# A change to a kernel

A Trainium2 kernel in raw Bass. Each change is traced through the code before it is run; then its result is given, and at the end why.

## The inputs

From the reference program:

~~~python
D_MODEL = 1024
BATCH = 1
SEQ = 512
DEPTH = 2
GRID_W = 64
CTX_LEN = 256
HEAD_DIM = 64
D_MIX = D_MODEL
D_MLSTM = D_MIX // 2
D_NA = D_MIX - D_MLSTM
H_MLSTM = D_MLSTM // HEAD_DIM
H_NA = D_NA // HEAD_DIM
N_GATE = 4 * H_MLSTM
D_IN = 4 * D_MLSTM + 3 * D_NA + N_GATE
MLSTM_CHUNK = 64
NA_ROWS_MAX = 8
NA_COLS = 16
D_FF = 4 * D_MODEL
N_MOD = 6
ROPE_BASE = 10000.0
EPS = 1e-6
F_BIAS_LO = 3.0
F_BIAS_HI = 6.0
N_A_LAYERS = DEPTH // 2
N_B_LAYERS = DEPTH - N_A_LAYERS
LRU_WIDTH = D_MODEL
LRU_BLOCKS = 8
LRU_BLOCK_W = LRU_WIDTH // LRU_BLOCKS
CONV_WIDTH = 4
LRU_C = 8.0
HEAD_DIM_2 = 128
Q_HEADS = D_MODEL // HEAD_DIM_2
KV_HEADS = 2
Q_PER_KV = Q_HEADS // KV_HEADS
DILATION_GROUPS = ((128, 1), (512, 4), (2048, 16))
N_GROUPS = len(DILATION_GROUPS)
ATT_BLOCK = 128
ROPE_DIM = HEAD_DIM_2 // 4
ROPE_THETA = 500000.0
FFN_HIDDEN = -(-8 * D_MODEL // (3 * 256)) * 256
NEG_INF = -1e30
_drawn_inputs = setup_inputs
def setup_inputs(seed=0):
    out = dict(first_inputs(seed))
    for name, value in second_inputs(seed + 1).items():
        if name != "x":
            out[name + "_2"] = value
    return out
def setup_inputs(seed=0):
    import zlib
    import numpy as np
    out = dict(_drawn_inputs(seed))
    spreads = {}
    factors = {'norm1_g': 4.801,
     'mlstm_norm_g': 8.0,
     'rpb': 8.0,
     'norm2_g': 3.442,
     'a_gate_a_b_2': 8.0,
     'a_gate_x_b_2': 8.0,
     'kv_norm_2': 5.385,
     'k_norm_2': 8.0,
     'b_norm_2': 8.0,
     'b_q_norm_2': 8.0,
     'b_ffn_norm_2': 7.402}
    for name, (base, spread) in spreads.items():
        noise = np.random.default_rng([zlib.crc32(name.encode()), seed]).standard_normal(out[name].shape)
        drawn = base * np.exp(spread * noise) if base else spread * noise
        out[name] = jnp.asarray(drawn.astype(out[name].dtype))
    for name, factor in factors.items():
        out[name] = (out[name] * factor).astype(out[name].dtype)
    return out
~~~

## The kernel

This version passes the check below. Parts that the changes do not touch are left out, as marked.

~~~python
from contextlib import ExitStack
from dataclasses import dataclass
import numpy as np
import concourse.bass as bass
from concourse import mybir
F32 = mybir.dt.float32
I32 = mybir.dt.int32
ALU = mybir.AluOpType
ACT = mybir.ActivationFunctionType
AX_X = mybir.AxisListType.X
P = 128
D = 1024
DT = D // P
SEQ, CTX = 512, 256
TOK = CTX + SEQ
CT, XT, TT = CTX // P, SEQ // P, TOK // P
DEPTH = 2
HD = 64
# ... lines 19 to 21 left out
ROWS, COLS, WIN = 8, 64, 16
NREL, CREL = 2 * ROWS - 1, 2 * WIN - 1
EPS = 1e-6
# ... lines 25 to 28 left out
DIL = 4
# ... lines 30 to 41 left out
    at = 0
# ... lines 43 to 57 left out
class Stage:
# ... lines 59 to 80 left out
    def last(self, kind, g):
# ... lines 82 to 86 left out
YA, SW0 = Stage("y", False, 108, 72, 4, 0, 0, -1, 2, 5), Stage("gated", False, 112, 76, 5, 32, 40, -1, 2, 6)
# ... lines 88 to 110 left out
def build(nc, xin, wall, wada, cvec, wgate, wlru, vec, bgate, con, mask2, rpb, pos, out, negd):
    with ExitStack() as ctx:
# ... lines 113 to 118 left out
        X_ = sb("X", DT * TOK)
        H_ = sb("H", DT * TOK)
        ring = sb("ring", RING * SLOT)
        B_ = sb("big", 24832)
        S_ = sb("scratch", 4864)
        con_s = sb("con", NCON)
        ones = sb("ones", 32)
# ... lines 126 to 137 left out
        small = sb("small", 512)
        rstd_s = sb("rstd_s", SEQ)
        num_b = sb("num_b", TT * HD)
        pos_s = sb("pos_s", SEQ, I32)
        eps_t = sb("eps_t", 1)
        psum = ctx.enter_context(nc.psum_tensor("psum", [P, 8 * 512], F32))
        X = X_[:].rearrange("p (k t) -> p k t", k=DT)
        H = H_[:].rearrange("p (k t) -> p k t", k=DT)
# ... lines 146 to 153 left out
        def bank(b, n=512, parts=P):
            return psum[0:parts, b * 512:b * 512 + n]
        def v(name, k=0, n=1):
            return vec_s[:, VEC[name][0] + k:VEC[name][0] + k + n]
# ... lines 158 to 167 left out
        VM = region(12288, TT, NH, HD + 1)
        OM = region(15408, TT, 512)
        VN = region(18480, TT, 512)
        HS = region(21552, 4, TT, P)
# ... lines 172 to 186 left out
        V2 = region(15360, 3, 4, 256)
# ... lines 188 to 190 left out
        HKP = region(18432, DT, SEQ)
# ... lines 192 to 196 left out
        VW = S_[:, 0:1560].rearrange("p (t i w) -> p t i w", t=TT, i=2)
# ... lines 198 to 213 left out
        acc_free = [sem(f"acc_free{p}") for p in range(2)]
# ... lines 215 to 220 left out
        dve_own = sem("dve_own")
# ... lines 222 to 227 left out
        sums_made = sem("sums_made")
        last_squared = sem("last_squared")
        std2_in = sem("std2_in")
        ssq_ready = sem("ssq_ready")
        std_done = sem("std_done")
        diag_done = sem("diag_done")
        rstd_ready = sem("rstd_ready")
        scaled_done = sem("scaled_done")
        h_ready = sem("h_ready")
# ... lines 237 to 292 left out
        c21_done = sem("c21_done")
# ... lines 294 to 303 left out
        hq_ready = sem("hq_ready")
# ... lines 305 to 323 left out
        q_std = sem("q_std")
# ... lines 325 to 370 left out
        sq_sum = [S_[:, 384 * a:384 * (a + 1)] for a in range(2)]
        sq_sum2 = [rstd_s[:, 256 * a:256 * (a + 1)] for a in range(2)]
        sq_part = [num_b, aT, eT]
# ... lines 374 to 382 left out
        def acc(u, n=512):
            return bank(u % 2, n)
# ... lines 385 to 503 left out
        def _(pe):
# ... lines 505 to 538 left out
            def fast_stage(st, y_ready=None, between=lambda x, i: None):
# ... lines 540 to 542 left out
                def product(x, i, b, cols, rhs, start, ready=None):
# ... lines 544 to 546 left out
                    for k in range(kt):
# ... lines 548 to 551 left out
                        mm = pe.matmul(fast_bank(st, q, b), lhsT, rhs(k), start=start and k == 0, stop=k == kt - 1,
                                       skip_group_check=True)
# ... lines 554 to 577 left out
                def first(x):
# ... lines 579 to 636 left out
            def norm(n):
                tl = tiles(NORMS[n])
                def column(t, squares, first):
                    c = 6 * 512 + t
                    return pe.matmul(psum[:, c:c + 1], squares, ones[:, 0:1], start=first, stop=True, skip_group_check=True)
                if n == 0:
                    for k in range(DT):
                        pe.wait_ge(sq_done, k + 1)
                        for t in tl:
                            mm = column(t, H[:, k, t * P:(t + 1) * P], k == 0 and t == tl[0])
                else:
                    pe.wait_ge(sums_made, n)
                    for i, (t, a, j) in enumerate(sum_tiles(n)):
                        column(t, sq_sum[a][:, j * P:(j + 1) * P], i == 0)
                        if n == 4:
                            column(t + 8, sq_sum2[a][:, j * P:(j + 1) * P], False)
                    pe.wait_ge(last_squared, n)
                    for t, a, j in sum_tiles(n):
                        if a == 0:
                            mm = column(t, sq_part[0][:, j * P:(j + 1) * P], False)
                            if n == 4:
                                mm = column(t + 8, sq_part[2][:, j * P:(j + 1) * P], False)
                mm.then_inc(ssq_ready, 1)
                pe.wait_ge(diag_done, n + 1)
                for r in range(2 if n == 4 else 1):
                    for t in tl:
                        b, at = (5, t * P) if t < CT else (4 + r, (t - CT) * P)
                        c = 6 + t + 46 * r
                        mm = pe.matmul(psum[:, b * 512 + at:b * 512 + at + P], small[:, c:c + 1].to_broadcast([P, P]), ident,
                                       start=True, stop=True)
                mm.then_inc(rstd_ready, 1)
# ... lines 668 to 776 left out
            def na_scores(l, u):
# ... lines 778 to 793 left out
                else:
                    for to, q0, n, k0 in NA_PARTS[q]:
                        for keys in (CTX + k0, 0):
                            for i in range(2):
                                hp, c0 = slice(64 * i, 64 * i + 64), at + 512 * i + (0 if keys else 256)
# ... lines 799 to 913 left out
            def na_attention(l):
                units, u0 = na_units(l), NA0[l]
                def scores(u):
# ... lines 917 to 926 left out
                    else:
                        for to, q0, n, k0 in NA_PARTS[q]:
                            for keys in (CTX + k0, 0):
                                for i in range(2):
                                    hp, c0 = slice(64 * i, 64 * i + 64), at + 512 * i + (0 if keys else 256)
# ... lines 932 to 993 left out
            for l in range(DEPTH):
# ... lines 995 to 997 left out
                for s in range(14):
                    def middle(f, s=s):
                        mixer_point(l, 4 * s + 2 * f)
                    def after(f, s=s):
# ... lines 1002 to 1011 left out
                for p in range(2):
                    pe.wait_ge(acc_free[p], w.unit // 2)
# ... lines 1014 to 1016 left out
                norm(2 * l + 1)
                fast_stage(MLP[l])
            norm(4)
            def lru_gates(i):
# ... lines 1021 to 1025 left out
                for g in range(2):
                    mm = pe.matmul(bank(4 + 2 * (i % 2) + g), LW[:, i, g, :], XC[:, i, :], start=True, stop=True)
                mm.then_inc(lru_mm, 1)
            for s in range(8):
                project(xq, normed=32 if s == 0 else None,
                        after=lambda f, s=s: lru_gates(2 * s + f - 1) if 1 <= 2 * s + f <= DT else None)
            for p in range(2):
                pe.wait_ge(acc_free[p], w.unit // 2)
# ... lines 1034 to 1041 stand in the diff
                        pe.wait_ge(acc_free[i % 2], (u_k + i) // 2 + 1)
                    else:
                        pe.wait_ge(q_squared, i - 5)
                if g:
                    pe.wait_ge(q_rows, g)
                for j, i in enumerate(sum_group(g)):
                    mm = pe.matmul(psum[32 * j:32 * j + 32, 3072:3584], ones[:, 0:32], head_squares(i), start=True, stop=True)
                mm.then_inc(q_ssq, 1)
            def group_turn(g):
# ... lines 1051 to 1053 left out
                for t in range(XT):
                    mm = pe.transpose(psum[:, 3584 + t * P:3584 + (t + 1) * P], SUM_ROWS[:, t * P:(t + 1) * P], ident)
                mm.then_inc(q_cols, 1)
            def sums_between(g):
                return lambda f: group_turn(g) if f else group_sums(g)
            def spread_key_norm(i):
# ... lines 1060 to 1062 left out
                for t in range(XT):
                    c = 320 + 4 * i + t
                    at = (4 + i % 2) * 512 + t * P
                    mm = pe.matmul(psum[:, at:at + P], small[:, c:c + 1].to_broadcast([P, P]), ident, start=True, stop=True)
                mm.then_inc(k_bc, 1)
            for s in range(3):
# ... lines 1069 to 1075 stand in the diff
            for p in range(2):
                pe.wait_ge(acc_free[p], w.unit // 2)
            def between_heads(x, i):
                if x % 2 and i == 6:
                    group_sums((x + 1) // 2)
# ... lines 1081 to 1085 left out
            fast_stage(HEADS, lambda h, k: pe.wait_ge(hq_ready, 4 * h + k + 1), between_heads)
            group_sums(7)
            pe.wait_ge(k_normed, 6)
            pe.wait_ge(c21_done, w.fast)
# ... lines 1090 to 1092 left out
            for p in range(2):
                pe.wait_ge(acc_free[p], w.unit // 2)
            fast_stage(YB, lambda h, k: None)
            norm(7)
            fast_stage(SW1)
            assert (w.slot, w.unit, w.fast) == (N_SLOTS, N_UNITS, N_FAST), (w.slot, w.unit, w.fast)
        @block.scalar
        def _(act):
# ... lines 1101 to 1103 left out
            def copy_unit(dst, scale, with_ctx, columns):
# ... lines 1105 to 1110 left out
                act.activation(to, src, ACT.Copy, scale=scale).then_inc(acc_free[w.unit % 2], 1)
                w.unit += 1
            def fast_stage(st):
                slots, q0 = st.slots(), st.q0
                def copy(q, i):
# ... lines 1116 to 1122 left out
                    act.activation(piece(st, p, q), fast_bank(st, q, b), ACT.Copy).then_inc(copied[i], 1)
# ... lines 1124 to 1127 left out
                for x, (kind, g, s) in enumerate(slots):
# ... lines 1129 to 1142 left out
                    if kind == "heads":
                        if s % 2:
                            sum_columns((s + 1) // 2)
                        act.wait_ge(prod[4], q + 1)
                        act.activation(QSQ[(2 * s + 1) % 8][:, 0:256], fast_bank(st, q, 1), ACT.Copy).then_inc(c21_done, 1)
# ... lines 1148 to 1156 stand in the diff
                    if st is MLP[1] and x == 1:
                        act.wait_ge(rope2_r, 1)
                        act.activation(ROT[2], ROT[0], ACT.Sin, scale=0.5)
                        act.activation(sin_t[0:ROPE2, :], ROT[0], ACT.Sin).then_inc(rope2_s, 1)
                w.slot += len(slots)
                w.fast += len(slots)
            def copy_tokens(f, dst, func, scale, with_ctx):
                half(w.unit % 2)
                if with_ctx:
                    out_c, shape = dst(f, 1)
                    act.activation(out_c, acc_ctx(w.unit).rearrange(shape[0], **shape[1]), func, scale=scale)
                out_x, shape = dst(CT + 2 * f, 2)
                act.activation(out_x, acc(w.unit).rearrange(shape[0], **shape[1]), func, scale=scale)\
                   .then_inc(acc_free[w.unit % 2], 1)
# ... lines 1171 to 1174 left out
            def squares():
                for k in range(DT):
                    act.wait_ge(x_in[k // 2], 16)
                    act.activation(H[:, k, :], X[:, k, :], ACT.Square).then_inc(sq_done, 1)
            def std(n):
                act.wait_ge(ssq_ready, n + 1)
                t = 0 if NORMS[n] else CT
                act.activation(small[:, t:TT], psum[:, 3072 + t:3072 + TT], ACT.Sqrt, bias=eps_t[:, 0:1],
                               scale=1.0 / D).then_inc(std_done, 1)
                if n == 4:
                    act.wait_ge(std2_in, 1)
                    act.activation(small[:, 64 + t:64 + TT], small[:, 58 + t:58 + TT], ACT.Sqrt, bias=eps_t[:, 0:1],
                                   scale=1.0 / D).then_inc(std_done, 1)
            def shifts(n, row):
                mod = mods[n // 2]
                for k in range(DT):
# ... lines 1191 to 1194 left out
                    act.activation(H[:, k, CTX:TOK], H[:, k, CTX:TOK], ACT.Identity, bias=mod[:, c:c + 1])\
                       .then_inc(h_ready, 1)
            def load_bias(l, h):
                act.dma_start(bias_b[h % 4], rpb[l * NH + h]).then_inc(bias_in[h % 4], 16)
            def na_exps(l, u):
                units, u0 = na_units(l), NA0[l]
                p, q = units[u]
                for i in range(2):
# ... lines 1203 to 1206 left out
                    for t in range(CT if q == "c" else 1):
                        x = SX[u % 2][:, i, t * CTX:(t + 1) * CTX] if q == "c" else SX[u % 2][:, i, :]
                        c = 4 * (u % 2) + 2 * i + t
                        ins = act.activation(x, x, ACT.Exp, bias=small[:, 192 + c:193 + c], scale=-1.0,
                                             accum_out=small[:, 496 + c:497 + c])
                    ins.then_inc(nP, 1)
            def na_turned(l, u):
# ... lines 1214 to 1217 left out
                act.activation(PTX[:, u % 2, :], psum[:, 2560:3584], ACT.Copy).then_inc(nPTs, 1)
            def na_out(l, u):
# ... lines 1220 to 1223 left out
                if q == "c":
                    act.activation(QN[:, p, 0:CTX], src, ACT.Copy).then_inc(nY, 1)
# ... lines 1226 to 1228 left out
                for at, n, c in NA_COLUMNS[q]:
                    ins = act.activation(y[:, :, c:c + n // ROWS], by_column(src[:, at:at + n]), ACT.Copy)
                ins.then_inc(nY, 1)
# ... lines 1232 to 1235 left out
            def ln_root(l, g):
                n = 4 * len(CHUNKS[l])
                act.wait_ge(ln_var, 2 * l + g + 1)
                act.activation(small[:, 144 + n * g:144 + n * (g + 1)], small[:, 96 + n * g:96 + n * (g + 1)], ACT.Sqrt,
                               bias=eps_t[:, 0:1], scale=1.0 / HD).then_inc(ln_std, 1)
# ... lines 1241 to 1253 left out
            def unit_exps(l, u):
                p, tl, _, _ = unit_parts(l, u)
                act.wait_ge(w_tri, 8 * l + u + 1)
                for i in range(2):
                    for n, t in enumerate(tl):
                        for d in range(2):
                            x, c = WB[u % 4][:, i, d, n * P:(n + 1) * P], t * 64 + 32 * d + 2 * p + i
                            ins = act.activation(x, x, ACT.Exp, bias=aT[:, c:c + 1])
                    ins.then_inc(w_exp, 1)
            def gate_columns(l):
# ... lines 1264 to 1267 left out
                act.activation(wsT[:], bank(7, TT * 64), ACT.Copy).then_inc(gates_Ts, 1)
            def gate_rows(l):
                act.wait_ge(gates_mm, l + 1)
                for g in range(2):
                    at = slice(64 * g, 64 * g + 64)
                    act.activation(rows[g][:, CTX:TOK], bank(4)[at, :], ACT.Identity, bias=bg[at, l:l + 1])
                    ins = act.activation(rows[g][:, 0:CTX], bank(5, CTX)[at, :], ACT.Identity, bias=bg[at, l:l + 1])
                ins.then_inc(gates_copied, 1)
                act.wait_ge(gate_abs, l + 1)
                act.activation(rows[3], rows[2], ACT.Exp, scale=-1.0).then_inc(gate_exp, 1)
# ... lines 1278 to 1313 left out
            def dilated_attention():
# ... lines 1315 to 1319 left out
                def turned(u):
# ... lines 1321 to 1323 left out
                    act.activation(PTs[u % 2][:, 0:512], bank(4), ACT.Copy).then_inc(aPTs, 1)
# ... lines 1325 to 1329 left out
            def turned_y(n0, n, scale, with_ctx, dst):
                for i in range(n):
# ... lines 1332 to 1335 left out
                    act.activation(o, src, ACT.Copy, scale=scale(i)).then_inc(acc_free[w.unit % 2], 1)
# ... lines 1337 to 1344 left out
            act.activation(small[:, 464:472], small[:, 448:456], ACT.Exp, scale=-1.0).then_inc(lam_exp, 1)
            act.wait_ge(ones_set, 1)
            for l in range(DEPTH):
                ctx_on = l == 0
                for p in range(2):
                    if l:
                        act.wait_ge(acc_free[p], w.unit // 2)
                if l:
                    act.wait_ge(c21_done, w.fast)
# ... lines 1354 to 1388 left out
            def lru_tile(i):
# ... lines 1390 to 1392 left out
                act.activation(LU[:, i, :], bank(b + 1), ACT.Tanh, bias=half_b[:, 8 + i:9 + i], scale=0.5).then_inc(lru_sig, 1)
# ... lines 1394 to 1398 left out
                act.activation(T2[i % 4], LA[:, i, :], ACT.Tanh, bias=back, scale=back).then_inc(lru_exp, 1)
            def lru_roots(t):
                act.wait_ge(lru_v, 4 * t + 4)
                x = XC[:, 4 * t:4 * t + 4, :]
                act.activation(x, x, ACT.Sqrt).then_inc(lru_sqrt, 1)
            def gelu_tanh(i):
                act.wait_ge(gelu_in, i + 1)
                act.activation(GB[i % 2], GB[i % 2], ACT.Tanh, scale=GELU_C).then_inc(gelu_sig, 1)
            for u in range(2 * DT):
                half(u % 2)
                src = acc(w.unit)
                if u < DT:
                    act.activation(XB[:, u, CONV - 1:CONV - 1 + SEQ], src, ACT.Copy)
                    act.activation(XC[:, u, :], src, ACT.Identity, bias=v("conv_b", u), scale=v("conv_w", 24 + u))\
                       .then_inc(acc_free[w.unit % 2], 1)
                else:
# ... lines 1415 to 1417 left out
                    act.activation(GT[:, i, :], src, ACT.Copy)
                    act.activation(GB[i % 2], src, ACT.Square, scale=0.044715 ** 0.5).then_inc(acc_free[w.unit % 2], 1)
# ... lines 1420 to 1425 left out
                if u > DT:
                    gelu_tanh(u - DT - 1)
            gelu_tanh(DT - 1)
            fast_stage(YA)
            std(5)
# ... lines 1431 to 1437 stand in the diff
                act.activation(KSQ[i], acc(w.unit), ACT.Square).then_inc(acc_free[w.unit % 2], 1)
                w.unit += 1
            def query_head(q, s, f):
                i = 2 * s + f
                act.wait_ge(c22_done if f else c12_done, q + 1)
                act.activation(Q2[:, i, :], QSQ[i % 8], ACT.Copy, scale=v("q_norm", i // 8)).then_inc(head_copied, 1)
                act.activation(QSQ[i % 8], QSQ[i % 8], ACT.Square).then_inc(q_squared, 1)
            def sum_rows(g):
                act.wait_ge(q_ssq, g + 1)
                if g:
                    act.wait_ge(q_cols, g)
                act.activation(SUM_ROWS, bank(6), ACT.Copy).then_inc(q_rows, 1)
            def sum_columns(g):
                act.wait_ge(q_cols, g + 1)
                n = len(sum_group(g))
# ... lines 1453 to 1477 stand in the diff
                                   s.rearrange("p (q j) -> p q j", q=DIL)))
            fast_stage(YB)
            std(7)
            fast_stage(SW1)
        @block.vector
        def _(dve):
# ... lines 1484 to 1490 left out
            def step(ins):
                own(ins)
                own.wait()
            def log_sigmoid(dst, x, e, t, z2, p):
                step(dve.tensor_scalar(t, e, 2.0, None, ALU.add))
                step(dve.reciprocal(t, t))
# ... lines 1497 to 1499 left out
                for odd in (15, 13, 11, 9, 7, 5, 3):
                    step(dve.scalar_tensor_tensor(p, p, 1.0 / odd, z2, ALU.add, ALU.mult))
# ... lines 1502 to 1517 left out
            def read_modulation(l, r0, r1):
                own.wait()
                m = mods[l][:].rearrange("p (r j) -> p r j", j=2)
                step(dve.tensor_tensor(m[:, r0:r1, :], sums[:].rearrange("p (r j) -> p r j", j=2)[:, r0:r1, :],
                                       v(f"b_ada{l}", r0, r1 - r0).unsqueeze(2).to_broadcast([P, r1 - r0, 2]), ALU.add))
                for a, row, g in ((a1[l], 8, f"norm1_{l}"), (a2[l], 32, f"norm2_{l}")):
                    if r0 <= row < r1:
                        step(dve.scalar_tensor_tensor(a[:].rearrange("p (r j) -> p r j", j=2), m[:, row:row + 8, :], 1.0,
                                                      v(g, 0, 8).unsqueeze(2).to_broadcast([P, 8, 2]), ALU.add, ALU.mult))
            def inverse(n):
                t = 0 if NORMS[n] else CT
                dve.wait_ge(std_done, n + 1 + (n > 4))
                r1 = small[:, 6 + t:12]
                if n < 4 or n > 4:
                    dve.reciprocal(r1, small[:, t:6]).then_inc(diag_done, 1)
                    return
                r1 = small[:, 52 + t:58]
                step(dve.reciprocal(r1, small[:, t:6]))
                step(dve.tensor_tensor(small[:, 12:16], r1, r1, ALU.mult))
                dve.tensor_tensor(small[:, 58 + t:64], psum[:, 3080 + t:3080 + TT], small[:, 12:16], ALU.mult).then_inc(std2_in, 1)
                dve.wait_ge(std_done, n + 2)
                step(dve.reciprocal(small[:, 70 + t:76], small[:, 64 + t:70]))
                dve.tensor_tensor(small[:, 6 + t:12], r1, small[:, 70 + t:76], ALU.mult).then_inc(diag_done, 1)
# ... lines 1541 to 1547 stand in the diff
                        if NORMS[n]:
                            dve.scalar_tensor_tensor(H[:, k, 0:CTX], X[:, k, 0:CTX], a[:, 2 * k + 1:2 * k + 2],
                                                     bank(5, CTX), ALU.mult, ALU.mult)
                        dve.scalar_tensor_tensor(H[:, k, CTX:TOK], X[:, k, CTX:TOK], a[:, 2 * k:2 * k + 1], bank(4),
                                                 ALU.mult, ALU.mult).then_inc(scaled_done, 1)
                    else:
                        g = g_sq[:, 8 + k:9 + k] if n == 4 else v(gain, k)
                        dve.scalar_tensor_tensor(H[:, k, CTX:TOK], X[:, k, CTX:TOK], g, bank(4), ALU.mult, ALU.mult)\
                           .then_inc(h_ready, 1)
                if n == 4:
                    own(dve.tensor_copy(rstd_s[:], bank(5)))
                    dve.wait_ge(h_ready, 40)
            def by_phase(ap):
                return ap.rearrange("p (j q) -> p q j", q=DIL)
            def phases(ap):
                return ap.rearrange("p (q j) -> p q j", q=DIL)
# ... lines 1564 to 1579 left out
            def mix_hidden_input(st):
                mix_input(st, lambda h, j: dve.wait_ge(h_ready, st.h0 + 4 * h + j + 1))
# ... lines 1582 to 1590 left out
            def rotary_cosine():
# ... lines 1592 to 1595 left out
                dve.tensor_scalar(cos_t[0:ROPE2, :], s2, -2.0, 1.0, ALU.mult, ALU.add).then_inc(rope2_tab, 1)
                dve.wait_ge(rope2_tab, 1)
            def fast_stage(st, between=None):
# ... lines 1599 to 1603 left out
                def to_x(k, a, c):
                    for x_of, cols, j in parts:
# ... lines 1606 to 1608 left out
                        if row < 0:
                            ins = dve.tensor_tensor(x, y, x, ALU.add)
                        else:
                            c0 = (k + row) * 2 + j
                            ins = dve.scalar_tensor_tensor(x, y, mod[:, c0:c0 + 1], x, ALU.mult, ALU.add)
                    return ins
                def add_squares(k, a):
                    x = x_half(st, k, a)
                    last = k == DT - 1 and a == 0
                    t = sq_part[0 if last else 1]
                    acc = sq_sum[a]
                    dst = (acc if k == 0 else t)[:, 0:n]
                    ins = dve.tensor_tensor(shaped(st, dst), x, x, ALU.mult)
                    if last and st.norm != 4:
                        ins.then_inc(last_squared, 1)
                        return
                    step(ins)
                    if st.norm == 4:
                        g, acc2 = g_sq[:, k:k + 1], sq_sum2[a][:, 0:n]
                        if last:
                            dve.tensor_scalar(sq_part[2][:, 0:n], dst, g, None, ALU.mult).then_inc(last_squared, 1)
# ... lines 1630 to 1632 left out
                        else:
                            own(dve.scalar_tensor_tensor(acc2, dst, g, acc2, ALU.mult, ALU.add))
                    if k:
                        ins = dve.tensor_tensor(acc[:, 0:n], acc[:, 0:n], t[:, 0:n], ALU.add)
                        if k == DT - 1 and st.norm != 4:
                            ins.then_inc(sums_made, 1)
                        else:
                            own(ins)
# ... lines 1641 to 1646 stand in the diff
                    p, b = {1: (0, 0), 6: (1, 2), 5: (2, 1)}[also]
                    dve.wait_ge(prod[i], q + 1)
                    dve.wait_ge(copied[also], q + 1)
                    dve.tensor_tensor(piece(st, p, q) if out is None else out, fast_bank(st, q, b), piece(st, p, q), ALU.add)\
                       .then_inc(done, 1)
                    dve.wait_ge(done, q + 1)
                def to_residual(q, s, hook, last):
                    for i, also, k, a, done in ((2, 1, 2 * s, 0, c11_done), (3, 6, 2 * s, 1, c12_done),
# ... lines 1655 to 1659 left out
                        if i == 7:
                            dve.tensor_tensor(c, fast_bank(st, q, b), c, ALU.add).then_inc(done, 1)
                            dve.wait_ge(done, q + 1)
                            step(to_x(k, a, c))
                        else:
                            step(dve.tensor_tensor(c, fast_bank(st, q, b), c, ALU.add))
                            to_x(k, a, c).then_inc(done, 1)
                            dve.wait_ge(done, q + 1)
                        if i == 2:
# ... lines 1669 to 1678 stand in the diff
                    t = [hid_mix(st, i, s) for i in range(4)]
                    pairs = st.pair0 + 4 * c + s + 1
                    took(2, q, c11_done, h11, 1)
                    dve.scalar_tensor_tensor(h11, h11, 0.0, h11, ALU.max, ALU.mult).then_inc(hid_first, 1)
                    dve.wait_ge(hid_first, pairs)
# ... lines 1684 to 1692 left out
                    dve.wait_ge(c21_done, q + 1)
# ... lines 1694 to 1697 left out
                def to_gated(q, s):
# ... lines 1699 to 1725 left out
                    dve.tensor_tensor(hA, fast_bank(st, q, 1), gA, ALU.mult).then_inc(c21_done, 1)
                    dve.wait_ge(c21_done, q + 1)
# ... lines 1728 to 1770 left out
            def gates(l):
# ... lines 1772 to 1794 left out
                dve.tensor_tensor(rows[7], rows[7], rows[6], ALU.add).then_inc(gate_m, 1)
            def rope(l, r):
# ... lines 1797 to 1801 left out
                dve.tensor_tensor(x, x, t, ALU.add).then_inc(rope_done, 1)
# ... lines 1803 to 1829 left out
            def unit_finish(l, u):
# ... lines 1831 to 1838 left out
                guard = eT[:].rearrange("p (t d r) -> p r t d", d=2, r=32)[:, 2 * p:2 * p + 2, t0:t0 + nt, :]\
# ... lines 1840 to 1856 left out
            def norm_lot(l, g):
# ... lines 1858 to 1860 left out
                mean, var, std = (small[:, c + n4 * g:c + n4 * (g + 1)].rearrange("p (x n) -> p x n", x=2) for c in (48, 96, 144))
# ... lines 1862 to 1873 left out
            def ln_scale(l, g):
                _, _, _, std, hs, _, spread = norm_lot(l, g)
# ... lines 1876 to 1879 left out
            def ln_gate(l, g):
# ... lines 1881 to 1884 left out
                for x in (2 * g, 2 * g + 1):
                    ins = dve.scalar_tensor_tensor(HS[:, x, t0:, :], OM[:, t0:, x * P:(x + 1) * P], 1.0, HS[:, x, t0:, :],
# ... lines 1887 to 1891 left out
            def na_extremes(l, u):
# ... lines 1893 to 1899 left out
                for i in range(2):
                    c, s0 = 4 * (u % 2) + 2 * i, 1536 + 512 * i
                    nm, first = small[:, 192 + c:194 + c], small[:, 208 + c:209 + c]
# ... lines 1903 to 1962 left out
            def dilated_attention():
                def scores(u):
# ... lines 1965 to 1973 left out
                    for i in (1, 2):
                        a = 344 + (i * 8 + h) * 4 + q
                        c0 = 128 + i * P
                        ins = dve.scalar_tensor_tensor(x[:, c0:c0 + P], psum[:, s + c0:s + c0 + P], small[:, a:a + 1],
# ... lines 1978 to 1980 left out
                    ins.then_inc(aRead, 1)
# ... lines 1982 to 1988 left out
                def finish(u):
# ... lines 1990 to 1995 left out
                    dve.tensor_scalar(Y2[:, q, h * P:(h + 1) * P], bank(6 + c, P), r, None, ALU.mult).then_inc(aY, 1)
# ... lines 1997 to 2007 left out
            dve.memset(ones[:], 1.0).then_inc(ones_set, 1)
# ... lines 2009 to 2029 left out
            for l in range(DEPTH):
# ... lines 2031 to 2045 left out
                for p in range(2):
                    dve.wait_ge(acc_free[p], w.unit // 2)
# ... lines 2048 to 2054 left out
            def conv(u):
                dve.wait_ge(acc_free[u % 2], (w.unit + u) // 2 + 1)
# ... lines 2057 to 2061 left out
            def lru_input(i):
# ... lines 2063 to 2065 left out
                dve.scalar_tensor_tensor(XC[:, i, :], LA[:, i, :], 1.0, T2[i % 4], ALU.add, ALU.mult).then_inc(lru_v, 1)
            def gelu_cube(i):
                dve.wait_ge(acc_free[i % 2], (w.unit + DT + i) // 2 + 1)
                dve.scalar_tensor_tensor(GB[i % 2], GB[i % 2], 1.0, GT[:, i, :], ALU.add, ALU.mult).then_inc(gelu_in, 1)
# ... lines 2070 to 2073 left out
            def gated(i):
                dve.wait_ge(gelu_sig, i + 1)
                dve.scalar_tensor_tensor(GT[:, i, :], GB[i % 2], 1.0, GT[:, i, :], ALU.add, ALU.mult).then_inc(gelu_done, 1)
# ... lines 2077 to 2079 left out
            for u in range(2 * DT):
# ... lines 2081 to 2090 left out
                if 1 <= u <= DT:
                    x = X[:, u - 1, CTX:TOK]
                    own(dve.scalar_tensor_tensor(x, x, v("final_g", u - 1), rstd_s[:], ALU.mult, ALU.mult))
            gated(DT - 1)
            skip(8, 16)
            mix_input(YA, lambda h, j: dve.wait_ge(hr_ready, 4 * h + j + 1))
            fast_stage(YA)
# ... lines 2098 to 2108 stand in the diff
                if i >= 2:
                    x, t, s, c = phases(x), phases(t), by_phase(s), by_phase(c)
                own(dve.tensor_tensor(t, t, s, ALU.mult))
                step(dve.tensor_tensor(x, x, c, ALU.mult))
                dve.tensor_tensor(x, x, t, ALU.add).then_inc(q_roped, 1)
            def query_scales(n, c0, c1):
                dve.wait_ge(q_std, n)
                q = small[:, 120 + c0:120 + c1]
                step(dve.reciprocal(q, small[:, c0:c1]))
                step(dve.tensor_scalar(q, q, P ** -0.5, None, ALU.mult))
            def scale_key(i):
                dve.wait_ge(k_bc, i + 1)
                dve.wait_ge(q_roped, i + 1)
                dve.tensor_tensor(K2[:, i, :], K2[:, i, :], bank(4 + i % 2), ALU.mult).then_inc(k_normed, 1)
            for i in range(4):
# ... lines 2124 to 2131 stand in the diff
                rotate(i)
            def turn_heads(s, f):
                i = 4 + 2 * s + f
                if s:
                    rotate(i)
                if i == 9:
                    dve.wait_ge(q_std, 1)
                    dve.reciprocal(small[:, 320:344], small[:, 200:224]).then_inc(k_inv, 1)
# ... lines 2140 to 2147 left out
            for p in range(2):
                dve.wait_ge(acc_free[p], w.unit // 2)
            mix_input(YB, lambda h, j: None)
            fast_stage(YB)
            norm(7, "b_ffn")
            mix_hidden_input(SW1)
            fast_stage(SW1)
            assert (w.slot, w.unit, w.fast) == (N_SLOTS, N_UNITS, N_FAST), (w.slot, w.unit, w.fast)
        @block.gpsimd
        def _(pool):
# ... lines 2158 to 2164 left out
            def mix_weights(st, after=lambda x: None):
                nonlocal mixes
                for x, (kind, g, s) in enumerate(st.slots()):
# ... lines 2168 to 2177 left out
                    pool.tensor_tensor(s1, a21, a22, ALU.add).then_inc(combo_own, 1)
# ... lines 2179 to 2188 left out
            for l in range(DEPTH):
# ... lines 2190 to 2194 left out
                def weigh_values(p):
                    for f in range(2):
                        par, n = block_unit(l, 8 + p // 2, f)
                        pool.wait_ge(acc_free[par], n)
# ... lines 2199 to 2201 left out
                    for d in range(2):
                        ins = pool.tensor_tensor(VW[:, :, :, 65 * d:65 * d + 65], VM[:, :, 2 * p:2 * p + 2, :],
                                                 ws[:, :, d, 2 * p:2 * p + 2].unsqueeze(3).to_broadcast([P, TT, 2, HD + 1]), ALU.mult)
                    ins.then_inc(vw_ready, 1)
                def add_triangles(u):
                    p, tl, n, t0 = unit_parts(l, u)
                    pool.wait_ge(w_in[u % 4], loaded(l, u))
                    for d in range(2):
                        x = WB[u % 4][:, :, d, 0:n].rearrange("p i (t c) -> p i t c", c=P)
                        ins = pool.tensor_tensor(x, x, tri[d].unsqueeze(1).unsqueeze(1).to_broadcast([P, 2, len(tl), P]), ALU.add)
                    ins.then_inc(w_tri, 1)
# ... lines 2213 to 2258 left out
def _na_columns():
# ... lines 2260 to 2262 left out
    first = np.zeros((4, P), int)
    first[1, 64:], first[2], first[3] = 32, 16, 32
    return q, first[:, :, None] + np.arange(32)
def _constants():
# ... lines 2267 to 2269 left out
    first = (p % HD) < HD // 2
# ... lines 2271 to 2277 left out
    cols = np.arange(COLS)
# ... lines 2279 to 2283 left out
    first = m < ROPE2 // 2
# ... lines 2285 to 2350 left out
    for name, (at, n) in VEC.items():
# ... lines 2352 to 2381 left out
~~~

## The check

Each version is built for the chip and then run in the instruction-level simulator with its race detector on. The run must end, and the outputs must be finite and agree with the reference within bounds. A version can fail by a data race, a semaphore race, a deadlock, NaN or inf, wrong values, a read of memory that it has not written, or a refusal by the build. The simulator fills memory that was never written with NaN and refuses most reads of bytes that still belong to an earlier tile. The race detector takes semaphore waits and drains, with what follows from them, as order. Queue order serves between TensorE's matmuls and transposes, except in the row-tile case below; on another engine it does not order a compute instruction's write after an earlier compute instruction's read, whatever the distance. It also counts as data races, when nothing orders them, two engines on one PSUM bank and 32-partition quadrant, reads included; two matmuls from different row tiles of one tiling mode into one bank and quadrant; and two Pool instructions in which different Q7 cores both read or both write the same 16 partitions, the cores being counted from each operand's start partition. A wait on an engine's compute instruction covers its earlier compute instructions. Most reads of SBUF or PSUM bytes last written under another tensor's name are refused, padding included.

## Change 1, to the kernel above

~~~diff
--- before.py
+++ after.py
@@ -1034,8 +1034,24 @@
             fast_stage(YA, lambda h, k: pe.wait_ge(hr_ready, 4 * h + k + 1))
             norm(5)
             fast_stage(SW0)
-            norm(6)
+            pe.wait_ge(c21_done, w.fast)
             u_k = w.unit
+            def token_squares():
+                def column(t, at, squares, first=False):
+                    c, n = 6 * 512 + t, squares.shape[-1]
+                    return pe.matmul(psum[at:at + n, c:c + 1], squares, ones[:, 0:1], start=first, stop=True,
+                                     skip_group_check=True)
+                def columns(part, a, first=False):
+                    for j in range(2):
+                        column(2 + 2 * a + j, 0, part[:, j * P:(j + 1) * P], first and j == 0)
+                    for q in range(DIL):
+                        mm = column(6 + q, 64 * a, part[:, 0:256].rearrange("p (j q) -> p q j", q=DIL)[:, q, :])
+                    return mm
+                pe.wait_ge(sums_made, 6)
+                for a in range(2):
+                    columns(sq_sum[a], a, a == 0)
+                pe.wait_ge(last_squared, 6)
+                columns(sq_part[0], 0).then_inc(ssq_ready, 1)
             def group_sums(g):
                 for i in sum_group(g):
                     if i < 6:
@@ -1069,7 +1085,7 @@
                 if s == 1:
                     pe.wait_ge(h_ready, 8 * 8)
                 project(xq if s == 0 else lambda k: HKP[:, k, :], normed=48 if s == 0 else None,
-                        after=sums_between(0) if s == 2 else None)
+                        after=sums_between(0) if s == 2 else (lambda f: token_squares() if f == 0 else None) if s == 0 else None)
             project_tokens(lambda k, t: H[:, k, t * P:(t + 1) * P], False)
             for s in range(2):
                 project_tokens(lambda k, t: HKP[:, k, (t - CT) * P:(t - CT + 1) * P], False)
@@ -1148,9 +1164,10 @@
                         act.wait_ge(c21_done, q + 1)
                         query_head(q, s, 1)
                         if s == 1:
-                            roots(200, 224)
+                            roots(200, 208, 32)
+                            roots(208, 224).then_inc(q_std, 1)
                         if s == 9:
-                            roots(224, 296)
+                            roots(224, 296).then_inc(q_std, 1)
                     if st.kind == "relu" and kind == "in":
                         act.wait_ge(prod[4], q + 1)
                         act.activation(hid_half(st, 4 + s, 0), fast_bank(st, q, 1), ACT.Relu).then_inc(c21_done, 1)
@@ -1431,7 +1448,9 @@
             fast_stage(SW0)
             act.wait_ge(c21_done, w.fast)
             act.dma_start(M2, mask2).then_inc(mask2_in, 16)
-            std(6)
+            def token_roots():
+                act.wait_ge(ssq_ready, 7)
+                act.activation(small[:, 16:24], psum[:, 3074:3082], ACT.Sqrt, bias=eps_t[:, 0:1], scale=1.0 / D).then_inc(std_done, 1)
             def head_tile(i, f):
                 half(f)
                 act.activation(K2[:, i, :], acc(w.unit), ACT.Copy, scale=v("k_norm", i // 2)).then_inc(head_copied, 1)
@@ -1453,25 +1472,35 @@
                 act.activation(small[:, 200 + 16 * g:200 + 16 * g + 4 * n].rearrange("p (j t) -> p j t", t=XT),
                                bank(7).rearrange("p (t j c) -> p j t c", t=XT, j=4)[:, 0:n, :, 0], ACT.Copy).then_inc(q_cols_out, 1)
                 act.wait_ge(q_cols_out, g + 1)
-            def roots(c0, c1):
-                act.activation(small[:, c0:c1], small[:, c0:c1], ACT.Sqrt, bias=eps_t[:, 0:1], scale=1.0 / P).then_inc(q_std, 1)
+            def roots(c0, c1, guard=36):
+                cols = small[:, c0:c1].rearrange("p (j t) -> p t j", t=XT)
+                for t in range(XT):
+                    ins = act.activation(cols[:, t, :], cols[:, t, :], ACT.Sqrt, bias=small[:, guard + t:guard + t + 1],
+                                         scale=1.0 / P)
+                return ins
             for s in range(3):
                 for f in range(2):
                     head_tile(2 * s + f, f)
+                    if s == 0 and f == 1:
+                        token_roots()
                     if s == 2:
                         (sum_columns if f else sum_rows)(0)
                 w.slot += 1
             for s in range(3):
                 for f in range(2):
                     half(f)
-                    act.activation(V2[:, s, 2 * f:2 * f + 2, :], acc(w.unit).rearrange("p (t c) -> p t c", t=2),
-                                   ACT.Copy).then_inc(acc_free[w.unit % 2], 1)
+                    act.wait_ge(diag_done, 7)
+                    for i in range(2):
+                        c = (24 if s == 0 else 28) + 2 * f + i
+                        ins = act.activation(V2[:, s, 2 * f + i, :], acc(w.unit)[:, 256 * i:256 * (i + 1)], ACT.Copy,
+                                             scale=small[:, c:c + 1])
+                    ins.then_inc(acc_free[w.unit % 2], 1)
                     w.unit += 1
                 w.slot += 1
             fast_stage(HEADS)
             sum_rows(7)
             sum_columns(7)
-            roots(296, 320)
+            roots(296, 320).then_inc(q_std, 1)
             dilated_attention()
             turned_y(8, DT, lambda i: 1.0, False,
                      lambda i, s: (H[:, i, CTX:TOK].rearrange("p (j q) -> p q j", q=DIL),
@@ -1541,7 +1570,7 @@
             def norm(n, gain):
                 if n:
                     inverse(n)
-                dve.wait_ge(rstd_ready, n + 1)
+                dve.wait_ge(rstd_ready, n + 1 - (n > 6))
                 for k in range(DT):
                     if n < 4:
                         a = gain
@@ -1641,6 +1670,10 @@
                             if k == DT - 1:
                                 own.wait()
                                 dve.sem_inc(sums_made, 1)
+                def gain_tile(k):
+                    if st is SW0:
+                        dve.tensor_scalar(H[:, k, CTX:TOK], X[:, k, CTX:TOK], v("kv_norm", k), None, ALU.mult)\
+                           .then_inc(h_ready, 1)
                 def relu2(x):
                     step(dve.scalar_tensor_tensor(x, x, 0.0, x, ALU.max, ALU.mult))
                 def took(i, q, done, out, also):
@@ -1669,10 +1702,13 @@
                             hook()
                         if last:
                             add_squares(k, a)
+                        if last and i == 3:
+                            gain_tile(2 * s)
                     dve.wait_ge(prod[4], q + 1)
                     to_x(2 * s + 1, 0, fast_bank(st, q, 1)).then_inc(c21_done, 1)
                     if last:
                         dve.wait_ge(c21_done, q + 1)
+                        gain_tile(2 * s + 1)
                         add_squares(2 * s + 1, 0)
                 def to_hidden(q, c, s, hook):
                     h11, h12, h21, h22 = (hid_half(st, 4 * h + s, a) for h in range(2) for a in range(2))
@@ -2098,11 +2134,12 @@
             norm(5, "a_ffn")
             mix_hidden_input(SW0)
             fast_stage(SW0)
-            norm(6, "kv_norm")
-            own(dve.tensor_copy(rstd_s[:], bank(4)))
             for k in range(DT):
-                dve.scalar_tensor_tensor(phases(HKP[:, k, :]), by_phase(X[:, k, CTX:TOK]), v("kv_norm", k),
-                                         by_phase(bank(4)), ALU.mult, ALU.mult).then_inc(h_ready, 1)
+                dve.tensor_scalar(phases(HKP[:, k, :]), by_phase(X[:, k, CTX:TOK]), v("kv_norm", k), None, ALU.mult)\
+                   .then_inc(h_ready, 1)
+            dve.wait_ge(std_done, 8)
+            own(dve.scalar_tensor_tensor(small[:, 32:40], small[:, 16:24], EPS, small[:, 16:24], ALU.mult, ALU.mult))
+            dve.reciprocal(small[:, 24:32], small[:, 16:24]).then_inc(diag_done, 1)
             def rotate(i):
                 dve.wait_ge(swap_in[i % 4], 32 * (i // 4 + 1))
                 x, t, s, c = rotary_part(i), SWAPPED[i % 4], sin_t[0:ROPE2, :], cos_t[0:ROPE2, :]
@@ -2124,8 +2161,8 @@
                 rotate(i)
             dve.wait_ge(half_done, 2 * (w.slot - w.fast + 4))
             for k in range(DT):
-                dve.scalar_tensor_tensor(phases(H[:, k, CTX:TOK]), by_phase(X[:, k, CTX:TOK]), v("b_norm", k),
-                                         by_phase(rstd_s[:]), ALU.mult, ALU.mult).then_inc(hq_ready, 1)
+                dve.tensor_scalar(phases(H[:, k, CTX:TOK]), by_phase(X[:, k, CTX:TOK]), v("b_norm", k), None, ALU.mult)\
+                   .then_inc(hq_ready, 1)
             skip(6, 12)
             mix_input(HEADS, lambda h, j: dve.wait_ge(hq_ready, 4 * h + j + 1))
             for i in (4, 5):
~~~

### Trace

1. Diff inventory, in order.
   - PE: `norm(6)` becomes a wait on `c21_done`. `token_squares` writes bank 6, columns 3074 to 3081, from `sq_sum` and `sq_part[0]`.
   - PE: `token_squares` is hooked into key slot s=0 after f=0.
   - ACT: `roots` is split, with increments of `q_std` at the call sites.
   - ACT: `std(6)` becomes `token_roots`, bank 6 to `small[16:24]`.
   - ACT: `roots` takes per-token biases from `small[32:40]`. `token_roots` is called after head 1. V2 is scaled by `small[24:32]`.
   - DVE: the `rstd_ready` wait is lowered for n > 6.
   - DVE: `gain_tile` writes H in the last lot of SW0 and increments `h_ready`.
   - DVE: HKP and the query H carry only gains. `small[24:40]` is made, with a `diag_done` increment.

2. PE wait. `pe.wait_ge(c21_done, w.fast)` stands before key units that write banks 0 and 1. Can SW0's consumers still be reading? The last `to_x(2 * s + 1, 0, fast_bank(st, q, 1)).then_inc(c21_done, 1)` is the DVE's final bank read. ACT's pieces pass through `dve.wait_ge(copied[also], q + 1)` in the printed combinations. The banks are free at that count.

3. Column geometry. For a=0, columns 2 and 3 take 128-token pieces, and columns 6 to 9 take 64 tokens each into partitions 0:64. For a=1, columns 4 and 5 take the pieces, and 6 to 9 go to partitions 64:128. In phase q the token is 4j+q, so tokens 256 to 511 give j=64 to 127, which matches 64*a. `part[:, 0:256]` rearranged and indexed at q has shape [128, 64], so `n` is 64 and the output spans two quadrants. Every matmul contracts over 128 partitions, so no different row tiles meet.

4. PSUM flags. Only a=0, j=0 has start=True. Its output covers four quadrants, so by the Trainium skill's PSUM page it clears the bits of all bank 6 on them. Column 4 is then overwritten on first write. Column 6, partitions 0:64, is overwritten by `sq_sum[0]` and added to by `sq_part[0]`; partitions 64:128 get `sq_sum[1]`. That gives the full sum, since the k=7, a=0 square is the one left out of `sq_sum` and delivered with `last_squared`.

5. Bank 6 afterwards. Could `group_sums(0)` start over bank 6 before `token_roots` reads it? It runs in slot s=2 and waits on `acc_free` for each key in its group. Heads 2 and 3 follow `token_roots` in ACT's program, and a wait on their increments covers it. Closed.

6. Normalisation counts.
   - `ssq_ready`: norms 0 to 5 give 6, `token_squares` gives 7, and norm 7 gives 8, which `std(7)` awaits.
   - `std_done`: norms 0 to 3 give 4, norm 4 gives 6, norm 5 gives 7, `token_roots` gives 8. DVE waits for 8, and `inverse(7)` waits for 7+1+1=9.
   - `diag_done`: 6, then 7 from the new reciprocal, then 8. PE's norm 7 waits for 8.
   - `rstd_ready`: PE's norms 0 to 5 and 7 give 7, and DVE waits for 8-1=7.
   
   All match.

7. `h_ready`. Norms 0 to 5 give 48. `gain_tile` runs twice for each of four s in the last lot, reaching 56, in k order 0,1,...,7. HKP adds 8, reaching 64. `normed=48` and `pe.wait_ge(h_ready, 8 * 8)` fit. Every increment past 48 is from the DVE, so no foreign increment fills the count.

8. `gain_tile` data. Is X[:, k] complete? For k=2s, i=2 finishes a=0 and i=3 finishes a=1, both followed by a wait on `done`. For k=2s+1, i=7 uses `step`, then `dve.wait_ge(c21_done, q + 1)`. Middle trip s=1: k=2 is written after i=3, k=3 after c21. X is final. H was the in-product input of SW0, and the last lot's product waits imply earlier PE matmuls finished. Whether a piece of SW0 lives in H stands in left-out lines.

9. HKP. DVE now writes it with no PE round trip. Could PE still read SW0's hidden data in B_? By then DVE has consumed every product, directly or through ACT's copies, so PE has completed them. Closed.

10. Deadlock. PE's `token_squares` needs DVE's SW0 squares only. DVE emits all HKP before waiting for `std_done` 8. ACT needs key units 0 and 1, both from H, then `ssq_ready` 7. PE's s=1 needs HKP, already emitted. No cycle.

11. Arithmetic. With σ = sqrt(ms + EPS), the normalised head has mean square ssq/(Pσ²). Dividing raw by sqrt(ssq/P + EPS σ²) gives the same result, and `small[32:40]` is σ·EPS·σ. Rotation is linear. Keys 0 and 1 occupy 200:208 in token order and use bias 32 to 35. Keys 2 to 5 (208:224) and the queries are in phase order with 36 to 39. V slot 0 uses 24+2f+i, later slots 28+2f+i. At f=1, i=1 these are 27 and 31, within range.

12. Who orders the new columns? `small[16:24]` passes through `std_done`. `small[24:32]` passes through `act.wait_ge(diag_done, 7)`. `small[32:40]` is an earlier DVE instruction than the awaited reciprocal, and ACT makes that wait in the V loop before any `roots`. Closed. These are SBUF [P,1] operands, legal for ACT. The printed code uses no other live column in 16:40 here.

13. `q_std`. The first `roots(200, 208, 32)` does not increment and the second does; ACT's in-order completion covers both. Totals remain 1, 2, 3. The strided columns are written in place, disjoint across t.

14. Lost ordering. Formerly ACT's `std(6)` held `head_tile(0)` until PE had read `sq_sum`. Now `act.activation(KSQ[0], ...)` and the swap DMA of head 0 may run while `token_squares` reads `S_[:, 0:256]`, `S_[:, 384:640]` and `num_b`. Does KSQ[0] or SWAPPED[0] lie there? Their definitions are left out. K2, V2 and HKP are in B_; no printed line puts KSQ on those bytes. M2's DMA already preceded `std(6)`, so it had no such protection before. The question stays open with no printed overlap.

15. The counters, phase mapping, guard algebra and bank 6 accumulation all hold. The riskiest new access is PE's late read of `sq_sum` beside head 0's squares; its closing line is not printed. For bank 6 the closing line is the `acc_free` wait in `group_sums`. The forecast is a pass, with a scratch race as the leading alternative.

Verdict before the run: it passes the check (chance of passing: 71 in 100).

### Result

The version passed the check. It also gave the right result on a Trainium2 chip.

## Why change 1 passed

A near version failed with a data race:

~~~text
PsumBankConflict: PSUM bank conflict (core 0): Activation READ(psum) and the earlier DVE READ(psum) both use PSUM bank 6, partitions 0-31, and nothing orders them: the earlier instruction is DVE instruction #2496 and engine Activation is only synchronized with DVE instructions through #2487.
[cut]
~~~

From that version to this one:

~~~diff
--- before.py
+++ after.py
@@ -2138,7 +2138,6 @@
                 dve.tensor_scalar(phases(HKP[:, k, :]), by_phase(X[:, k, CTX:TOK]), v("kv_norm", k), None, ALU.mult)\
                    .then_inc(h_ready, 1)
-            dve.wait_ge(ssq_ready, 7)
-            own(dve.tensor_scalar(small[:, 32:40], psum[:, 3074:3082], EPS / D, EPS * EPS, ALU.mult, ALU.add))
             dve.wait_ge(std_done, 8)
+            own(dve.scalar_tensor_tensor(small[:, 32:40], small[:, 16:24], EPS, small[:, 16:24], ALU.mult, ALU.mult))
             dve.reciprocal(small[:, 24:32], small[:, 16:24]).then_inc(diag_done, 1)
             def rotate(i):
~~~

The place most easily broken is PSUM bank 6 after `token_squares`. ACT takes the token roots from `psum[:, 3074:3082]` once `ssq_ready` is 7. DVE needs EPS·σ² for the same tokens.

This version derives it from SBUF. `dve.wait_ge(std_done, 8)` comes first, then `scalar_tensor_tensor(small[:, 32:40], small[:, 16:24], EPS, small[:, 16:24], ALU.mult, ALU.mult)`. Here DVE has no bank 6 read, and its wait covers ACT's write of `small[16:24]`.

The near version waited only for `ssq_ready` 7 and read `psum[:, 3074:3082]` on DVE. ACT was released by the same count, so neither reader waited for the other. The message names an Activation read and an earlier DVE read of bank 6, partitions 0-31, with Activation synchronised only through #2487 while the DVE read is #2496. The ACT read is likely the Sqrt in `token_roots`; the message does not name it.

The value is unchanged: σ² = ssq/D + EPS, so EPS·σ² = ssq·EPS/D + EPS².

The deciding rule is in the message and in the Trainium skill's PSUM page: two engines may not use one bank and quadrant at once, read against read included. The near version on a chip: not run.

The trace in hindsight. The forecast was right. Step 12 comes closest to the cause: `small[16:24]` "passes through `std_done`". It never asks whether DVE still reads bank 6 itself; step 5 weighs only PE's writes against ACT's read. The counts in steps 6, 7 and 13 and the algebra in step 11 recount correctly. 

Step 14 rested on left-out definitions of KSQ, SWAPPED and K2, and step 8 on left-out placements in H. The simulator pass settles both doubts for the checker: no unordered overlap was reported on those bytes. The chip run shows a right result but proves no ordering.

To carry over. When a change has a second engine derive a value from a PSUM sum, list every engine's reads of that bank and quadrant. Two readers released by the same semaphore count are unordered, and taking the value from the first reader's SBUF result behind its completion wait removes the conflict.
